# A change to a kernel

A Trainium2 kernel in Tile. Each change is traced through the code before it is run; then its result is given, and at the end why.

## The inputs

From the reference program:

~~~python
D_MODEL = 1024
BATCH = 1
SEQ = 256
DEPTH = 1
MIX_WIDTH = D_MODEL
M_HEADS = 4
M_HEAD_DIM = (MIX_WIDTH // 2) // M_HEADS
M_WIDTH = M_HEADS * M_HEAD_DIM
CONV_WIDTH = 4
CHUNK = 64
D_HEADS = 4
D_HEAD_DIM = (MIX_WIDTH // 2) // (2 * D_HEADS)
D_WIDTH = D_HEADS * 2 * D_HEAD_DIM
Q_BLOCK = 128
P_HEADS = 8
N_KEYS = 128
N_EXPERTS = N_KEYS * N_KEYS
P_TOPK = 16
P_QUERY_DIM = 256
P_HALF = P_QUERY_DIM // 2
TOKEN_BLOCK = 128
EPS = 1e-6
NEG = -1e30
N_HEADS = 8
HEAD_DIM = 64
ATTN_WIDTH = N_HEADS * HEAD_DIM
IDX_HEADS = 8
IDX_DIM = 64
TOPK_MAX = 256
CONV_CH = 512
CONV_WIDTH_2 = 31
D_FF = -(-8 * D_MODEL // (3 * 256)) * 256
N_MOD = 6
_drawn_inputs = setup_inputs
def setup_inputs(seed=0):
    out = dict(first_inputs(seed))
    for name, value in second_inputs(seed + 1).items():
        if name != "x":
            out[name + "_2"] = value
    return out
def setup_inputs(seed=0):
    import zlib
    import numpy as np
    out = dict(_drawn_inputs(seed))
    spreads = {}
    factors = {'norm1_g': 8.0,
     'conv_b': 8.0,
     'mlstm_norm_g': 8.0,
     'lambda_k1': 4.907,
     'lambda_q2': 5.778,
     'lambda_k2': 7.214,
     'diff_norm_g': 8.0,
     'norm2_g': 8.0,
     'peer_sub_keys': 2.794,
     'peer_u': 3.217,
     'peer_v': 2.68,
     'norm_mix_g_2': 4.287,
     'b_dw_2': 8.0,
     'conv_ln_g_2': 24.161,
     'conv_ln_b_2': 25.595,
     'norm_ffn_g_2': 8.0,
     'norm_final_g_2': 7.75}
    for name, (base, spread) in spreads.items():
        noise = np.random.default_rng([zlib.crc32(name.encode()), seed]).standard_normal(out[name].shape)
        drawn = base * np.exp(spread * noise) if base else spread * noise
        out[name] = __import__('jax').numpy.asarray(drawn.astype(out[name].dtype))
    for name, factor in factors.items():
        out[name] = (out[name] * factor).astype(out[name].dtype)
    return out
~~~

## The kernel

This version passes the check below. Parts that the changes do not touch are left out, as marked.

~~~python
import math
from collections import deque
from contextlib import ExitStack
import numpy as np
import concourse.bass as bass
import concourse.bacc as bacc
import concourse.tile as tile
from concourse import mybir
from concourse._compat import with_exitstack
from concourse.bass_utils import run_bass_kernel_spmd as _run
F32 = mybir.dt.float32
F32R = mybir.dt.float32r
BF = mybir.dt.bfloat16
F16 = mybir.dt.float16
U32 = mybir.dt.uint32
I32 = mybir.dt.int32
AF = mybir.ActivationFunctionType
OP = mybir.AluOpType
AX = mybir.AxisListType
PSUM = bass.MemoryType.PSUM
DRAM = bass.MemoryType.DRAM
T = 256
D = 1024
C = D // 128
EPS = 1e-6
LAM_INIT = 0.8 - 0.6 * math.exp(0.0)
MASKED = -1e30
TAKEN = -3e38
NB = 128
NPRE = 68
UTOP = 2
UKEEP = 7
TG = 16
OG = 8
RC = 16
RW = 8
GI = 8
LOADS = 9
SPLITS = 4
GSCALE = 32768.0
FA = 4
CT = "422666666664664654564455666677675764"
DE = (4, 6)
SC = (("s", "s", "a3"), ("s", "s", "a3", "a0", "a1"))
CH = "00001001221103110111101002120011"
FW = 2
PA = 7
HP = "0000001000000000100000000000000001000000"
SMALL = {}
# ... lines 50 to 56 left out
NSMALL = _o
class Kx:
    def __init__(self, ctx, tc, a, order):
        self.tc, self.nc, self.a, self.order = tc, tc.nc, a, order
        p = lambda **kw: ctx.enter_context(tc.tile_pool(**kw))
# ... lines 62 to 73 left out
        self.hi_dve = {k for k, f in zip(order, HP) if f == "1"}
        self.tasks, self.chores = [], deque()
        self.side_cycle, self.side_i = ("s",), 0
    def load(self, n, u):
        if (n, u) in self.seen:
            return
        d = self.a[n]
        u0 = u - u % 2
        k = min(2, d.shape[0] - u0)
        t = self.wraw.tile([128, 2, 1024], F32, name="raw")
        self.nc.sync.dma_start(t[:, :k], d[u0:u0 + k].rearrange("u p f -> p u f"))
        for i in range(k):
            self.raw[n, u0 + i] = t[:, i]
            self.seen.add((n, u0 + i))
    def fill(self, hi=None, lo=None):
        o = self.order
        while self.nload < min(len(o), self.pos + LOADS) and (hi is None or self.pos):
            self.load(*o[self.nload])
            self.nload += 1
        while self.nhi < min(len(o), self.pos + SPLITS + 1 if hi is None else hi):
            k = o[self.nhi]
            t = self.whip.tile([128, 1024], F32R, name="whi")
            if k in self.hi_dve:
                self.nc.vector.tensor_copy(t, self.raw[k])
            else:
                self.nc.scalar.copy(t, self.raw[k])
            self.ready[k] = t
            self.nhi += 1
        while self.nlo < min(len(o), self.pos + SPLITS if lo is None else lo):
            k = o[self.nlo]
            t = self.wlop.tile([128, 1024], F32R, name="wlo")
# ... lines 105 to 109 left out
    def w(self, n, u, fill=True):
        assert self.order[self.pos] == (n, u), (self.order[self.pos], n, u)
        if fill:
            self.fill()
        self.pos += 1
        return self.ready.pop((n, u))
    def tick(self, chores=1):
        for g in list(self.tasks):
            if next(g, self) is self:
                self.tasks.remove(g)
        for _ in range(chores):
            if self.chores:
                self.chores.popleft()()
    def drain(self):
        while self.tasks:
            self.tick(0)
    def main(self):
        return self.mainp.tile([128, 512], F32, name="m")
    def side(self):
        t = self.side_cycle[self.side_i % len(self.side_cycle)]
        self.side_i += 1
        if t == "s":
            return self.sidep.tile([128, 512], F32, name="s")
        return self.accp.tile([128, 512], F32, name=t)
    def bank(self, i):
        return self.accp.tile([128, 512], F32, name=f"a{i}")
    def sm(self, name):
        a, b = SMALL[name]
        return self.small[:, a:b]
    def mm3(self, out, w, x, start, stop):
        mm = self.nc.tensor.matmul
        kw = dict(skip_group_check=True)
        mm(out, w[0], x[0], start=start, stop=False, **kw)
        mm(out, w[0], x[1], start=False, stop=False, **kw)
        mm(out, w[1], x[0], start=False, stop=stop, **kw)
    def chunk(self, w, x, out, nk=8, off=0):
        for k in range(nk):
            s = slice(off + k * 128, off + (k + 1) * 128)
            self.mm3(out, (w[0][:, s], w[1][:, s]), (x[0][:, k], x[1][:, k]), k == 0, k == nk - 1)
    def unit(self, n, u, x):
        w = self.w(n, u)
        p = self.main()[:, :T]
        self.chunk(w, x, p)
        return p
    def units(self, n, u, x, get, fill=True):
        ws = [self.w(n, u, fill), self.w(n, u + 1, False)]
        ps = [get(i)[:, :T] for i in range(2)]
        for k in range(8):
            for w, p in zip(ws, ps):
                s = slice(k * 128, (k + 1) * 128)
                self.mm3(p, (w[0][:, s], w[1][:, s]), (x[0][:, k], x[1][:, k]), k == 0, k == 7)
        return ps
# ... lines 162 to 171 left out
        def step(n):
            if ahead:
                s = slice(n * 128, (n + 1) * 128)
                for w, p in zip(ws, outs):
                    self.mm3(p[:, :T + 2], (w[0][:, s], w[1][:, s]), (hi[:, n], lo[:, n]), n == 0, n == 7)
# ... lines 177 to 206 left out
    def settle_raw(self, i, rstd, t, scale=1.0):
        nc, p = self.nc, self.outs[i]
        b = self.normp.tile([128, 1], F32, name="stb", bufs=6)
        nc.vector.tensor_scalar(b, p[:, T:T + 1], scale, None, op0=OP.mult)
        nc.vector.tensor_tensor(t, p[:, :T], rstd, op=OP.mult)
        return t, b
    def settle(self, i, rstd, out, func=AF.Identity, scale=1.0):
        t, b = self.settle_raw(i, rstd, out, scale)
        self.nc.scalar.activation(t, t, func, bias=b, scale=scale)
    def kunit(self, n, u, x, banks, first, last):
        w = self.w(n, u)
        for i in range(8):
            s = slice(i * 128, (i + 1) * 128)
            self.mm3(banks[i // 2][:, (i % 2) * T:(i % 2 + 1) * T], (w[0][:, s], w[1][:, s]), x,
                     first and i % 2 == 0, last)
    def kpair(self, units, xs, banks, first, last):
        ws = [self.w(n, u, i == 0) for i, (n, u) in enumerate(units)]
        for b in range(4):
            for w, x, f, l in zip(ws, xs, (first, False), (False, last)):
                for i in (2 * b, 2 * b + 1):
                    s = slice(i * 128, (i + 1) * 128)
                    self.mm3(banks[b][:, (i % 2) * T:(i % 2 + 1) * T], (w[0][:, s], w[1][:, s]), x,
                             f and i % 2 == 0, l)
    def split(self, hi, lo, src):
        self.nc.scalar.copy(hi, src)
        self.nc.vector.tensor_tensor(lo, src, hi.bitcast(F32), op=OP.subtract)
    def rsqrt_start(self, v, shape, pool, eps=EPS):
        nc = self.nc
        y = pool.tile(shape, F32, name="rs_y")
        t = pool.tile(shape, F32, name="rs_t", bufs=1)
        nc.scalar.activation(t, v, AF.Ln, bias=self.eps[:shape[0]] if eps else 0.0)
        nc.scalar.activation(y, t, AF.Exp, scale=-0.5)
        return v, y, t, eps
    def rsqrt_end(self, r):
        nc = self.nc
        v, y, t, eps = r
        nc.vector.scalar_tensor_tensor(t, v, eps, y, op0=OP.add, op1=OP.mult)
        nc.vector.scalar_tensor_tensor(t, t, -0.5, y, op0=OP.mult, op1=OP.mult)
        nc.vector.scalar_tensor_tensor(y, t, 1.5, y, op0=OP.add, op1=OP.mult)
        return y
    def rsqrt(self, v, shape, pool, eps=EPS):
        return self.rsqrt_end(self.rsqrt_start(v, shape, pool, eps))
    def row_rstd(self, v, table, eps=EPS):
        r = self.rsqrt_start(v, [128, T], self.normp, eps)
        self.nc.scalar.preload_act_table_set(table)
        return self.rsqrt_end(r)
    def mean_sq(self, ps, x, c, n, pool, mat=None, scale=1.0):
        sq = pool.tile([128, T], F32, name="sq", tag="sq")
        self.nc.scalar.activation(sq, x, AF.Square, scale=scale)
        self.nc.tensor.matmul(ps, self.mean_d if mat is None else mat, sq, start=c == 0, stop=c == n - 1)
    def modulated(self, rstd, gain, shift):
        nc = self.nc
        hi, lo = self.pair()
        ts = []
        self.fill(self.pos + 3, self.nlo)
        for c in range(9):
            if c < 8:
                t = self.normp.tile([128, T], F32, name="mdt", bufs=2)
# ... lines 265 to 274 left out
    def pair(self):
        return [self.normp.tile([128, 8, T], F32R, name=n) for n in ("hi", "lo")]
    def lnexp(self):
        self.nc.scalar.preload_act_table_set("natural_log_exp_and_others")
    def top16(self, groups):
        v = self.nc.vector
        for s, w, val, idx in groups:
            v.max(val[:, 0:8], s)
        for s, w, val, idx in groups:
            v.max_index(idx[:, 0:8], val[:, 0:8], s)
        for s, w, val, idx in groups:
            v.match_replace(w, val[:, 0:8], s, TAKEN)
        for s, w, val, idx in groups:
            v.max(val[:, 8:16], w)
        for s, w, val, idx in groups:
            v.max_index(idx[:, 8:16], val[:, 8:16], w)
    def mod_chunk(self, i, u, w, pool):
        junk = pool.tile([128, 1024], BF, name="junk", bufs=1)
        self.nc.vector.scalar_tensor_tensor(junk, w, 0.5, self.silu_c[i], op0=OP.mult, op1=OP.mult,
                                            accum_out=self.mod[i][:, u:u + 1])
    def mod_chores(self, seq, pool, ahead, queue, first=None):
        raw = {}
        def load(j, queue=queue):
            if j < len(seq):
                i, u = seq[j]
                raw[j] = pool.tile([128, 1024], F32, name="mraw", tag="mraw", bufs=ahead)
                queue.dma_start(raw[j], self.c_rows(i) if u is None else self.a[("ada_w", "w_ada")[i]][u])
        def one(j):
            i, u = seq[j]
            if u is None:
                self.silu_c[i] = pool.tile([128, D], F32, name="silu", bufs=1)
                self.silu_vec(i, raw.pop(j))
            else:
                self.mod_chunk(i, u, raw.pop(j), pool)
            load(j + ahead)
# ... lines 310 to 312 left out
    def mod_bias(self, i, c0, c1):
        m = self.mod[i]
        b = self.sm("ada_b" if i == 0 else "b_ada")
        self.nc.vector.tensor_tensor(m[:, c0:c1], m[:, c0:c1], b[:, c0:c1], op=OP.add)
    def make_gain(self, j, scale, g):
        o = self.gain[:, 8 * j:8 * j + 8]
        self.nc.vector.scalar_tensor_tensor(o, scale, 1.0, g, op0=OP.add, op1=OP.mult)
        return o
    def c_rows(self, i):
        c = self.a[("c", "c_2")[i]]
        return bass.AP(tensor=c.tensor, offset=c.offset, ap=[[0, 128], [1, D]])
    def silu_vec(self, i, c):
        nc, t = self.nc, self.silu_c[i]
        nc.scalar.activation(t, c, AF.Tanh, scale=0.5)
        nc.vector.scalar_tensor_tensor(t, t, 1.0, c, op0=OP.add, op1=OP.mult)
    def setup(self):
        nc, a, const = self.nc, self.a, self.const
        self.eps = const.tile([128, 1], F32, name="eps")
        nc.vector.memset(self.eps, EPS)
        self.one = const.tile([128, 1], F32, name="one")
        nc.vector.memset(self.one, 1.0)
        self.mean_d = const.tile([128, 128], F32, name="mean_d")
        nc.vector.memset(self.mean_d, 1.0 / D)
        self.gain = const.tile([128, 32], F32, name="gain")
        self.mean_c = const.tile([128, 128], F32, name="mean_c")
        nc.vector.memset(self.mean_c, 1.0 / 512)
        io = const.tile([128, 128], F32, name="io")
        nc.gpsimd.iota(io, pattern=[[1, 128]], base=0, channel_multiplier=-1, allow_small_or_imprecise_dtypes=True)
        self.ident = const.tile([128, 128], F32, name="ident")
        nc.vector.tensor_scalar(self.ident, io, 0.0, None, op0=OP.is_equal)
        self.cmask = const.tile([128, 128], F32, name="cmask")
        nc.vector.tensor_scalar(self.cmask, io, 0.0, MASKED, op0=OP.is_gt, op1=OP.mult)
    def setup_rows(self, pool):
        nc = self.nc
        self.rowone = pool.tile([128, 4, 4], F32, name="rowone")
        nc.vector.memset(self.rowone, 0.0)
        self.rowmean = pool.tile([128, 4, 4], F32, name="rowmean")
# ... lines 350 to 353 left out
        self.sel = pool.tile([4, 4, 128], F32, name="sel")
# ... lines 355 to 357 left out
        self.zrow = pool.tile([4, T], F32, name="zrow")
        nc.vector.memset(self.zrow, 0.0)
        self.orow = pool.tile([4, T], F32, name="orow")
        nc.vector.memset(self.orow, 1.0)
    def token_major(self, n, x, dst, chores, each=None):
        ps = [self.bank(0), self.bank(1)]
        for u in range(4):
            w = self.w(n, u)
            for i in range(2):
                k = 2 * u + i
                for tt in range(2):
                    s = slice(tt * 128, (tt + 1) * 128)
                    m = slice(i * 512, (i + 1) * 512)
                    self.mm3(ps[tt], (x[0][:, k, s], x[1][:, k, s]), (w[0][:, m], w[1][:, m]), k == 0, k == 7)
                if each:
                    each(k)
            if u < 3:
                self.tick(next(chores))
        for tt in range(2):
            self.nc.scalar.copy(dst[:, tt], ps[tt])
        self.tick(next(chores))
    def block1_mix(self):
        nc, tc, a = self.nc, self.tc, self.a
        self.mod = [self.const.tile([128, 48], F32, name=f"mod{i}") for i in range(2)]
        mt = self.mod[0]
        with ExitStack() as ctx:
            big = ctx.enter_context(tc.tile_pool(name="b1", bufs=1))
            tmp = ctx.enter_context(tc.tile_pool(name="b1t", bufs=2))
# ... lines 386 to 388 left out
            craw = tmp.tile([128, D], F32, name="mraw", bufs=2)
            nc.sync.dma_start(craw, self.c_rows(0))
            self.silu_c[0] = tmp.tile([128, D], F32, name="silu", bufs=1)
# ... lines 392 to 394 left out
            held = [big.tile([128, 8, T + 2], F32, name=f"hold{j}") for j in range(4)]
            hold = [t.rearrange("p k t -> p (k t)")[:, :2048].rearrange("p (u f) -> p u f", u=2) for t in held]
            wg = big.tile([128, 8, 36], F32, name="wgate")
            lq = big.tile([128, 4, 64], F32, name="lq")
            def sc_load(j):
                t = self.wraw.tile([128, 2, 1024], F32, name="raw")
                nc.sync.dma_start(t, pair(8 + 2 * j))
                return t
# ... lines 403 to 431 left out
            xs = big.tile([128, 8, T], F32, name="xs", tag="yhi")
            wgh = big.tile([128, 8, 36], F32R, name="wgate_h")
            wgl = big.tile([128, 8, 36], F32R, name="wgate_l")
            self.split(wgh, wgl, wg)
            def scaled(j):
                for c in range(2 * j, min(2 * j + 2, 8)):
                    nc.vector.scalar_tensor_tensor(xs[:, c], self.x[:, c], gn[:, c:c + 1], rstd,
                                                   op0=OP.mult, op1=OP.mult)
# ... lines 440 to 458 left out
            R = lambda n: big.tile([4, T], F32, name=n)
# ... lines 460 to 462 left out
            acol = big.tile([128, 2, 4], F32, name="acol")
            gr = self.side()
            def gate(k):
                self.mm3(gr[:36, :T], (wgh[:, k], wgl[:, k]), (hi[:, k], lo[:, k]), k == 0, k == 7)
            def gates():
# ... lines 468 to 485 left out
                nc.vector.tensor_copy(acol, p[:, :8].rearrange("p (s h) -> p s h", s=2))
            self.token_major("w_mv", h, vm, iter([0] * 4), gate)
            self.chores.extend(self.mod_chores([(0, u) for u in range(16, 40)], tmp, 2, nc.sync))
            self.tasks.append(gates())
            self.tick(0)
            qk = [heads(hold[1][:, i]) for i in range(2)]
            cw, cb = self.sm("conv_w"), self.sm("conv_b")
            nT, so = (heads(hold[2][:, i]) for i in range(2))
            yhi = big.tile([128, 8, T], F32R, name="yhi", tag="yhi")
            ylo = big.tile([128, 8, T], F32R, name="ylo")
            rden = self.bank(2)
            def conv(p, ch, dst):
                ac = tmp.tile([128, T], F32, name="cacc", bufs=2)
                nc.scalar.activation(ac, p, AF.Identity, scale=cw[:, ch * 4 + 3:ch * 4 + 4], bias=cb[:, ch:ch + 1])
                for d in range(1, 4):
                    nc.vector.scalar_tensor_tensor(ac[:, d:], p[:, :T - d], cw[:, ch * 4 + 3 - d:ch * 4 + 4 - d],
                                                   ac[:, d:], op0=OP.mult, op1=OP.add)
                yield
                th = tmp.tile([128, T], F32, name="cth")
                nc.scalar.activation(th, ac, AF.Tanh, scale=0.5)
                yield
                nc.vector.scalar_tensor_tensor(dst, th, 1.0, ac, op0=OP.add, op1=OP.mult)
            def mlstm(hd):
# ... lines 509 to 514 left out
                Dw = tmp.tile([128, 2, T], F32, name="Dw", bufs=2)
# ... lines 516 to 545 left out
                sq = tmp.tile([128, T], F32, name="sq1", tag="sq")
                nc.scalar.copy(nT[:, hd], pn[:, :T])
                nc.scalar.activation(sq, nT[:, hd], AF.Square)
                yield
                nc.tensor.matmul(rden[:4, T:], self.rowmean[:, hd], sq, start=False, stop=hd == 3,
# ... lines 551 to 564 left out
                hg = big.tile([128, 4], F32, name="hg")
                nc.vector.tensor_scalar(hg, self.sm("mlstm_norm_g"), 0.5, None, op0=OP.mult)
                yield
                for i in range(4):
# ... lines 569 to 571 left out
                    nc.tensor.matmul(pb, self.sel[:, i], rd, start=True, stop=True)
                    nc.vector.scalar_tensor_tensor(nT[:, i], nT[:, i], hg[:, i:i + 1], pb, op0=OP.mult, op1=OP.mult)
            ch = iter([int(n) for n in CH])
            self.side_cycle = SC[0]
            for u in range(8):
                p = self.unit("w_mqk", u, h)
                self.tasks.append(conv(p, (u % 2) * 4 + u // 2, qk[u % 2][:, u // 2]))
                if u % 2 == 1:
                    self.tasks.append(mlstm(u // 2))
                self.tick(next(ch))
            lam = big.tile([128, 2], F32, name="lam")
            lj = tmp.tile([128, T], F32, name="lj", tag="sq")[:, :64]
# ... lines 584 to 587 left out
            nlam = big.tile([128, 1], F32, name="nlam")
            nc.vector.tensor_tensor(nlam, lam[:, 1:2], lam[:, 0:1], op=OP.subtract)
            nc.vector.tensor_scalar(nlam, nlam, LAM_INIT, None, op0=OP.subtract)
            dg = big.tile([128, 1], F32, name="dg")
            nc.vector.tensor_scalar(dg, self.sm("diff_norm_g"), 1.0 - LAM_INIT, None, op0=OP.mult)
            self.token_major("w_dv", h, vd, ch)
            qd, oT = (heads(hold[3][:, i]) for i in range(2))
            kd = [big.tile([128, 2, T], F32, name=f"kd{i}") for i in range(2)]
# ... lines 596 to 598 left out
            def diff(hd, tt):
                ns = 128 * (tt + 1)
                t0 = tt * 128
                yield
                if tt:
                    yield
                p = self.side().rearrange("p (a s) -> p a s", a=2)
                for i in range(2):
                    nc.tensor.matmul(p[:, i, :ns], qd[:, hd, t0:t0 + 128], kd[hd % 2][:, i, :ns],
                                     start=i == 0, stop=True, skip_group_check=True)
                S = tmp.tile([128, 2, T], F32, name="S", bufs=3)
                mx = tmp.tile([128, 2], F32, name="mx", bufs=4)
                Z = tmp.tile([128, 2], F32, name="Z", bufs=4)
                nc.vector.tensor_tensor(S[:, :, t0:ns], p[:, :, t0:ns],
                                        self.cmask[:, None].to_broadcast([128, 2, 128]), op=OP.add)
                if tt:
                    nc.scalar.copy(S[:, :, :t0], p[:, :, :t0])
                nc.vector.tensor_reduce(mx, S[:, :, :ns], axis=AX.X, op=OP.max, negate=True)
                yield
                for i in range(2):
                    nc.scalar.activation(S[:, i, :ns], S[:, i, :ns], AF.Exp, bias=mx[:, i:i + 1],
                                         accum_out=Z[:, i:i + 1])
                yield
                nc.vector.reciprocal(Z, Z)
                nc.vector.tensor_tensor(Z[:, 1:2], Z[:, 1:2], nlam, op=OP.mult)
                nc.scalar.mul(S[:, 1, :ns], S[:, 1, :ns], Z[:, 1:2])
                nc.vector.scalar_tensor_tensor(S[:, 0, :ns], S[:, 0, :ns], Z[:, 0:1], S[:, 1, :ns],
                                               op0=OP.mult, op1=OP.add)
                yield
                pt = self.side()
                for s in range(tt + 1):
                    nc.tensor.transpose(pt[:, s * 128:(s + 1) * 128], S[:, 0, s * 128:(s + 1) * 128], self.ident)
                aT = tmp.tile([128, 2, 128], F32, name="aT", bufs=2)
                nc.scalar.copy(aT[:, :tt + 1], pt[:, :ns].rearrange("p (s t) -> p s t", t=128))
                yield
                po = self.side()
                for s in range(tt + 1):
                    nc.tensor.matmul(po[:, :128], vd[:, s, hd * 128:(hd + 1) * 128], aT[:, s],
                                     start=s == 0, stop=s == tt)
                nc.scalar.copy(oT[:, hd, t0:t0 + 128], po[:, :128])
            osq = heads(hold[0][:, 0])
            def diff_end(hs, wait):
                for _ in range(wait):
                    yield
                sq = [osq[:, i] for i in hs]
                for i, q in zip(hs, sq):
                    nc.scalar.activation(q, oT[:, i], AF.Square)
                yield
                pr = self.side()
                for i, q in zip(hs, sq):
                    nc.tensor.matmul(pr[:4, :T], self.rowmean[:, i], q, start=i == hs[0], stop=i == hs[-1])
                yield
                f = self.rsqrt(pr[:4, :T], [4, T], tmp)
                yield
                for i in hs:
                    pb = self.side()[:, :T]
                    nc.tensor.matmul(pb, self.sel[:, i], f, start=True, stop=True)
                    od = tmp.tile([128, T], F32, name="od")
                    nc.vector.scalar_tensor_tensor(od, oT[:, i], dg, pb, op0=OP.mult, op1=OP.mult)
                    self.split(yhi[:, 4 + i], ylo[:, 4 + i], od)
            for u in range(8):
                p = self.unit("w_dqk", u, h)
                hd = u // 2
                if u % 2 == 0:
                    nc.scalar.mul(qd[:, hd], p, 0.125)
                else:
                    for i in range(2):
                        r = slice(64 * i, 64 * i + 64)
                        nc.scalar.copy(kd[hd % 2][r, i], p[r])
                    self.tasks += [diff(hd, 0), diff(hd, 1)]
                self.tick(next(ch))
            self.tasks += [diff_end((0, 1, 2), DE[0]), diff_end((3,), DE[1])]
            for u in range(4):
                p = self.unit("w_mo", u, h)
                nc.scalar.activation(so[:, u], p, AF.Tanh, scale=0.5)
                self.tick(next(ch))
                nc.vector.scalar_tensor_tensor(nT[:, u], so[:, u], 1.0, nT[:, u], op0=OP.add, op1=OP.mult)
                self.split(yhi[:, u], ylo[:, u], nT[:, u])
            self.lnexp()
            self.side_cycle = ("s",)
            banks = [self.bank(i) for i in range(4)]
            for k in range(4):
                self.kunit("w_out", k, (yhi[:, k], ylo[:, k]), banks, k == 0, False)
                self.tick(next(ch))
            for k in range(4, 6):
                self.kunit("w_out", k, (yhi[:, k], ylo[:, k]), banks, False, False)
                self.tick(next(ch))
            self.drain()
            while self.chores:
# ... lines 688 to 690 left out
            gn = self.make_gain(1, mt[:, 32:40], self.sm("norm2_g"))
            self.kpair([("w_out", k) for k in (6, 7)], [(yhi[:, k], ylo[:, k]) for k in (6, 7)], banks, False, True)
            xg = [big.tile([128, 8, T + 2], F32R, name=f"xg{j}", tag=f"hold{2 + j}") for j in range(2)]
            sq = heads(hold[1].rearrange("p u f -> p (u f)"))
# ... lines 695 to 697 left out
    def peer(self):
# ... lines 699 to 701 left out
        big = ctx.enter_context(tc.tile_pool(name="pb", bufs=1))
        actp = ctx.enter_context(tc.tile_pool(name="pact", bufs=NPRE + 1))
        drp = ctx.enter_context(tc.tile_pool(name="pdr", bufs=1, space=DRAM))
        c1 = ExitStack()
        pz = c1.enter_context(tc.tile_pool(name="pz", bufs=1))
        ig = pz.tile([128, 2, T, 2], F16, name="ig")
# ... lines 708 to 710 left out
        pk = c2.enter_context(tc.tile_pool(name="pk", bufs=1))
        c2a = ExitStack()
        pkk = c2a.enter_context(tc.tile_pool(name="pkk", bufs=1))
        keys = pkk.tile([128, 16, 128], F32, name="keys")
# ... lines 715 to 717 left out
        qp0 = pk.tile([128, 2, T], F32, name="qp0")
# ... lines 719 to 721 left out
        for i in range(2):
            acts[i] = actp.tile([128, T], F32, name="act")
            self.settle(2 + i, rstd, acts[i], AF.Gelu)
        gd = drp.tile([128, T // TG, 128, TG], F32, name="gd")
        def U(b):
            p = self.unit("peer_u", b, h)
            acts[b] = t = actp.tile([128, T], F32, name="act")
            nc.scalar.activation(t, p, AF.Gelu)
        pre = deque(range(2, NPRE))
        with c2:
            pkt = c2a.enter_context(tc.tile_pool(name="pkt", bufs=2))
            sx = [pk.tile([128, 8, 2, 16], U32, name=f"sx{i}") for i in range(2)]
            fx = [pk.tile([128, 8, 16], U32, name=f"fx{i}") for i in range(2)]
            fv = [pk.tile([128, 8, 16], F32, name=f"fv{i}") for i in range(2)]
            pick = pk.tile([128, 16, 8, 16], BF, name="pick")
            identb = pk.tile([128, 128], BF, name="identb")
            nc.scalar.copy(identb, self.ident)
            def topk(hd, qp):
                ps = [self.side(), self.side()]
# ... lines 741 to 745 left out
                sv_ = [pkt.tile([128, 2, 16], F32, name=f"sv{i}") for i in range(2)]
                grp = []
                for tt in range(2):
                    for i in range(2):
                        w = pkt.tile([128, 128], F32, name=f"tkw{tt}{i}", bufs=1)
                        grp.append((ps[tt][:, i * 128:(i + 1) * 128], w, sv_[tt][:, i], sx[tt][:, hd, i]))
                self.top16(grp)
                yield
                grp = []
                for tt in range(2):
                    cf = pkt.tile([128, 80], F32, name=f"cand{tt}", bufs=1)
# ... lines 757 to 762 left out
                    w = pkt.tile([128, 80], F32, name=f"cw{tt}", bufs=1)
                    grp.append((cf, w, fv[tt][:, hd], fx[tt][:, hd]))
                self.top16(grp)
            self.tasks.append(topk(0, qp0))
            for hd in range(1, 8):
                qp = pkt.tile([128, 2, T], F32, name="qp", bufs=2)
                if hd == 1:
                    for i, p in enumerate(self.units("w_query", 2, h, lambda i: self.bank(2 + i), False)):
                        nc.scalar.copy(qp[:, i], p)
                        self.tick()
                for i in range(2 if hd > 1 else 0):
                    p = self.unit("w_query", 2 * hd + i, h)
                    nc.scalar.copy(qp[:, i], p)
                    self.tick()
                self.tasks.append(topk(hd, qp))
                if hd == 3:
# ... lines 779 to 788 left out
            pf_ = c2.enter_context(tc.tile_pool(name="pf", bufs=1))
            pft = c2.enter_context(tc.tile_pool(name="pft", bufs=2))
            posT = pf_.tile([128, 2, T], F32, name="posT")
            sxT = pf_.tile([128, 2, T], BF, name="sxT")
            def finish():
                g = [pf_.tile([128, 8, 16], F32, name=f"g{tt}") for tt in range(2)]
                pf = [pf_.tile([128, 2, 8, 16], F32, name=f"pf{tt}") for tt in range(2)]
                sxf = [pf_.tile([128, 2, 8, 16], F32, name=f"sxf{tt}") for tt in range(2)]
# ... lines 797 to 800 left out
                for tt in range(2):
                    pi = pft.tile([128, 2, 8, 16], U32, name="pi")
# ... lines 803 to 805 left out
                    rm = pft.tile([128, 2, 8, 16], F32, name="rm")
# ... lines 807 to 809 left out
                    gm = pft.tile([128, 8, 16], F32, name="gm")
# ... lines 811 to 816 left out
                for tt in range(2):
                    gz = pft.tile([128, 8], F32, name="gz")
# ... lines 819 to 836 left out
                slot = pf_.tile([128, T], F32, name="slot")
# ... lines 838 to 841 left out
                for a0 in range(0, 16, FA):
                    cur = []
                    for a in range(a0, a0 + FA):
# ... lines 845 to 847 left out
                        t = pft.tile([128, 2 * T], BF, name="hit", bufs=2 * FA)
# ... lines 849 to 866 left out
        with ExitStack() as c3:
            pg = c3.enter_context(tc.tile_pool(name="pg", bufs=1))
            pgt = c3.enter_context(tc.tile_pool(name="pgt", bufs=2))
            iob = pg.tile([128, 128], F16, name="iob")
# ... lines 871 to 874 left out
            def spread(c):
                if c < T // RC:
                    sh = [128, 2, RC * 2, RW]
                    rep[c] = t = pgt.tile(sh, F16, name="rep")
                    s = ig[:, :, c * RC:(c + 1) * RC].rearrange("p k t j -> p k (t j)")
                    nc.scalar.copy(t, s[:, :, :, None].to_broadcast(sh))
            def onehots(og):
# ... lines 882 to 886 left out
                o = pgt.tile([128, OG, 2, 128], F16, name="o")
                go = pgt.tile([128, OG, 2, 128], F16, name="go")
# ... lines 889 to 897 left out
            for og in range(T // OG):
# ... lines 899 to 901 left out
                if og % (TG // OG) == 0:
                    stg = pgt.tile([128, 128, TG], F32, name="stg")
# ... lines 904 to 917 left out
        with ExitStack() as c4:
            pv = c4.enter_context(tc.tile_pool(name="pv", bufs=2))
            seq = [(0, None)] + [(0, u) for u in range(40, 48)] + [(1, None)] + [(1, u) for u in range(48)]
            gts = {}
            def gload(i):
                if i * GI < NB:
                    gts[i] = gt = pv.tile([128, 8 * (T + 2)], F32, name="gt")[:, :8 * T].rearrange(
                        "p (g e) -> p g e", g=T // TG)
                    (nc.gpsimd if i < 2 else nc.scalar).dma_start(gt, gd[:, :, i * GI:(i + 1) * GI].rearrange("p g i t -> p g (i t)"))
            wts = {}
            def w_mult(b):
                if b >= NB:
                    return
                t = acts[b]
                gv = gts[b // GI][:, :, (b % GI) * TG:(b % GI + 1) * TG]
                tv = t.rearrange("p (g t) -> p g t", t=TG)
                nc.vector.tensor_tensor(tv, tv, gv, op=OP.mult)
                if b % GI == GI - 1:
                    gload(b // GI + 2)
            def w_hi(b):
                if b < NB:
                    wts[b] = pv.tile([128, T], F32R, name="wh", bufs=4)
                    nc.scalar.copy(wts[b], acts[b])
            def w_lo(b):
                if b < NB:
                    wl = pv.tile([128, T], F32R, name="wl", bufs=3)
                    nc.vector.tensor_tensor(wl, acts.pop(b), wts[b].bitcast(F32), op=OP.subtract)
                    wts[b] = (wts[b], wl)
# ... lines 946 to 970 left out
            f2 = pv.tile([128, 8], F32, name="f2", bufs=1)
            nc.vector.scalar_tensor_tensor(f2, fg, 1.0 / D, fg, op0=OP.mult, op1=OP.mult)
            fmean = pv.tile([128, 8, 128], F32, name="fmean", tag="mraw", bufs=2)
# ... lines 974 to 982 left out
            xg = [pv.tile([128, 8, T + 2], F32R, name=f"xg{j}", tag="gt") for j in range(2)]
            self.ps_x = self.residual(banks, mt[:, 40:48],
                                      [actp.tile([128, T], F32, name="act") for _ in range(9)], fmean,
                                      ([("w_u", i) for i in range(4)], gn, m1[:, 0:8], xg))
            self.v1 = self.normp.tile([128, T], F32, name="v1")
            nc.scalar.copy(self.v1, self.ps_x[:, :T])
            ms = actp.tile([128, T], F32, name="act")
# ... lines 990 to 993 left out
    def block2(self):
# ... lines 995 to 997 left out
        with ExitStack() as ctx:
            big = ctx.enter_context(tc.tile_pool(name="b2", bufs=1))
            tmp = ctx.enter_context(tc.tile_pool(name="b2t", bufs=2))
# ... lines 1001 to 1004 left out
            dw = big.tile([128, 124], F32, name="dw")
            nc.scalar.mul(dw, self.sm("w_dw"), 0.5)
            bd = self.sm("b_dw")
            hlb = big.tile([128, 4], F32, name="hlb")
            nc.scalar.mul(hlb, self.sm("conv_ln_b"), 0.5)
            hgm = big.tile([128, 8], F32, name="hgm")
            nc.scalar.mul(hgm, mt[:, 16:24], 0.5)
            qi = big.tile([128, 4, T], F32, name="qi", tag="qi")
            ki = big.tile([128, 2, T], F32, name="ki")
            nc.gpsimd.memset(ki[64:, 0], 0.0)
            nc.gpsimd.memset(ki[:64, 1], 0.0)
            wic = big.tile([128, 2, 8], F32, name="wic")
            score = big.tile([128, 2, T], F32, name="score")
            dist = big.tile([128, 2, T], F32, name="dist")
            nc.gpsimd.iota(dist, pattern=[[128, 2], [-1, T]], base=0, channel_multiplier=1,
                           allow_small_or_imprecise_dtypes=True)
            wiT = big.tile([8, T], F32, name="wiT")
            def weights():
                yield
                p = self.side()
                for tt in range(2):
                    nc.tensor.transpose(p[:, tt * 8:tt * 8 + 8], wiT[:, tt * 128:(tt + 1) * 128], self.ident[:8, :8])
                nc.vector.tensor_copy(wic, p[:, :16].rearrange("p (a b) -> p a b", a=2))
            def index(c, tt):
# ... lines 1029 to 1035 left out
                rl = tmp.tile([128, 2, T], F32, name="rl")
# ... lines 1037 to 1045 left out
            def select():
# ... lines 1047 to 1053 left out
                for r in range(8):
                    m8 = [tmp.tile([128, 8], F32, name=f"m8{tt}") for tt in range(2)]
# ... lines 1056 to 1071 left out
            PAD = 30
            z = big.tile([128, 4, PAD + T], F32, name="z")
            nc.gpsimd.memset(z[:, :, :PAD], 0.0)
            zc = big.tile([128, 4, T], F32, name="zc")
            zb = []
            def tap(c, k):
                w = dw[:, c * 31 + k:c * 31 + k + 1]
                zp = zb[c % 2][:, (c // 2) * T:(c // 2 + 1) * T]
                if k == 0:
                    nc.vector.tensor_scalar(zp, z[:, c, 0:T], w, bd[:, c:c + 1], op0=OP.mult, op1=OP.add)
                else:
                    nc.vector.scalar_tensor_tensor(zp, z[:, c, k:k + T], w, zp, op0=OP.mult, op1=OP.add)
            done = []
            lg, lb = self.sm("conv_ln_g"), self.sm("conv_ln_b")
            def ln():
# ... lines 1087 to 1094 left out
                sq = big.tile([128, 4, T], F32, name="lsq", tag="qi")
# ... lines 1096 to 1108 left out
                th = big.tile([128, 4, PAD + T], F32, name="lth", tag="z")[:, :, :T]
# ... lines 1110 to 1115 left out
                ch = big.tile([128, 4, PAD + T], F32R, name="ch", tag="z")[:, :, :T]
                nc.scalar.copy(ch, zc)
                yield
                cl = big.tile([128, 4, T], F32R, name="cl", tag="qi")
# ... lines 1120 to 1127 left out
            for c in range(4):
                sg = tmp.tile([128, T], F32, name="sg")
# ... lines 1130 to 1166 left out
            q2 = big.tile([128, 4, T], F32, name="q2", tag="q2")
            k2 = [big.tile([128, 2, T], F32, name=f"k2_{i}") for i in range(4)]
# ... lines 1169 to 1171 left out
            v2 = big.tile([128, 2, 512], F32, name="v2")
            gates = big.tile([128, 16, T], F32, name="gates")
            aT2 = big.tile([128, 4, T], F32, name="aT2")
            ah = big.tile([128, 4, T], F32R, name="ah")
            al = big.tile([128, 4, T], F32R, name="al")
            def attn(hp, tt):
# ... lines 1178 to 1180 left out
                S = tmp.tile([128, 2, T], F32, name="S2", bufs=4)
                mx = tmp.tile([128, 2], F32, name="mx2", bufs=4)
                Z = tmp.tile([128, 2], F32, name="Z2", bufs=4)
# ... lines 1184 to 1196 left out
                aT = tmp.tile([128, 2, 2, 128], F32, name="aTt", bufs=3)
# ... lines 1198 to 1265 left out
            xg = [big.tile([128, 8, T + 2], F32R, name=f"xg{j}") for j in range(2)]
# ... lines 1267 to 1272 left out
        with ExitStack() as ctx:
            big = ctx.enter_context(tc.tile_pool(name="f2", bufs=1))
            tmp = ctx.enter_context(tc.tile_pool(name="f2t", bufs=5))
            rstd = self.row_rstd(self.ps_x[:, :T], "exp_and_others")
            h = self.modulated(rstd, gn, mt[:, 24:32])
            hgf = big.tile([128, 8], F32, name="hgf")
            nc.scalar.mul(hgf, mt[:, 40:48], 0.5)
            nf = a["w_ffn_out"].shape[0]
            fg = big.tile([128, 2, 512], F32, name="fg")
            act = {}
            def ffn_out(j):
                self.kunit("w_ffn_out", j, act.pop(j), banks, j == 0, j == nf - 1)
            raw = [[tmp.tile([128, T], F32, name=f"st{k}", bufs=2) for k in range(3)] for _ in range(2)]
            bias = []
            for j in range(2):
                t, b = self.settle_raw(2 * j, rstd, raw[j][0])
                bias.append((b, self.settle_raw(2 * j + 1, rstd, raw[j][1])[1]))
                self.fill(self.pos + 4 + j, self.pos + 4 + j)
                half = self.normp.tile([128, 1], F32, name="stb", bufs=6)
                nc.vector.tensor_scalar(half, b, 0.5, None, op0=OP.mult)
                nc.scalar.activation(raw[j][2], t, AF.Tanh, bias=half, scale=0.5)
                nc.scalar.activation(t, t, AF.Identity, bias=b)
            self.fill(self.pos + 6, self.pos + 6)
            for j in range(nf):
                sa = tmp.tile([128, T], F32, name="sa")
                if j < 2:
                    p, q, th = raw[j]
                else:
                    if j == 2:
                        p, q = self.units("w_ffn_in", 4, h, lambda i: self.side(), False)
                    else:
                        p = self.unit("w_ffn_in", 2 * j, h)
                    th = sa
                    nc.scalar.activation(th, p, AF.Tanh, scale=0.5)
                nc.vector.scalar_tensor_tensor(sa, th, 1.0, p, op0=OP.add, op1=OP.mult)
                if j > 2:
                    q = self.unit("w_ffn_in", 2 * j + 1, h)
                if j < 2:
                    nc.vector.scalar_tensor_tensor(sa, q, bias[j][1], sa, op0=OP.add, op1=OP.mult)
                else:
                    nc.vector.tensor_tensor(sa, q, sa, op=OP.mult)
                act[j] = tuple(tmp.tile([128, T], F32R, name=n) for n in ("fh", "fl"))
                self.split(*act[j], sa)
                if j == 3:
                    banks = [self.bank(i) for i in range(4)]
                if j == 2:
                    self.fill()
# ... lines 1320 to 1329 left out
            z = big.tile([128, 2, 2, 512], F32, name="z")
            ss = [big.tile([128, 2], F32, name=f"ss{i}") for i in range(2)]
# ... lines 1332 to 1338 left out
            for i in range(2):
                for tt in range(2):
                    junk = tmp.tile([128, 512], F32, name="junk", bufs=2)
                    nc.scalar.activation(junk, tok[tt][i], AF.Square, scale=1.0 / 32, accum_out=ss[i][:, tt:tt + 1])
            for tt, i in ((0, 0), (1, 0), (0, 1)):
                nc.vector.tensor_tensor(z[:, tt, i], tok[tt][i], fg[:, i], op=OP.mult)
            ms = tmp.tile([128, 2], F32, name="ms")
# ... lines 1346 to 1356 left out
def unit_order():
    o = []
    add = lambda n, us: o.extend((n, u) for u in us)
    add("w_mv", range(4))
    add("w_mqk", range(8))
    add("w_dv", range(4))
    add("w_dqk", range(8))
    add("w_mo", range(4))
# ... lines 1365 to 1389 left out
def body(ctx, tc, a, out):
    ctx.enter_context(tc.manual_schedule())
    kx = Kx(ctx, tc, a, unit_order())
    kx.out = out
    kx.x = kx.const.tile([128, 8, T], F32, name="x")
    kx.small = kx.const.tile([128, NSMALL], F32, name="small")
    kx.block1_mix()
    kx.peer()
    kx.block2()
def _cols(w):
    k, n = w.shape
    return w.reshape(k // 128, 128, n // 128, 128).transpose(2, 1, 0, 3).reshape(n // 128, 128, k)
def _vec(v):
    return v.reshape(-1, 128).T
def prepare(**i):
    i = {k: np.asarray(v) for k, v in i.items()}
    w = i["w_in"][0]
    o = {}
    mq, mk, mv, mo, mi, mf, dq, dk, dv = np.split(
        w, [512, 1024, 1536, 2048, 2052, 2056, 2568, 3080], axis=1)
    def inter(a, b):
        a, b = _cols(a), _cols(b)
        return np.stack([a, b], axis=1).reshape(-1, 128, a.shape[2])
    def tokmaj(a):
        return a.reshape(4, 2, 128, 512).transpose(0, 2, 1, 3).reshape(4, 128, 1024)
    def half(a):
        return a.reshape(4, 128, 4, 2, 128).transpose(2, 1, 3, 0, 4).reshape(4, 128, 1024)
# ... lines 1417 to 1422 left out
    o["w_gate"] = g.reshape(8, 128, 36).transpose(1, 0, 2)
    o["w_dqk"], o["w_dv"] = inter(dq, dk), tokmaj(dv)
    o["w_mqk"], o["w_mv"], o["w_mo"] = inter(mq, mk), tokmaj(mv), _cols(mo)
    o["w_out"] = i["w_out"][0].reshape(8, 128, 1024)
    o["lam"] = np.concatenate([i["lambda_q1"], i["lambda_k1"], i["lambda_q2"], i["lambda_k2"]], axis=0)
# ... lines 1428 to 1431 left out
    w = i["w_in_2"][0]
    q, k, v, qi, ki, wi, ua, ug, ga, gb = np.split(
        w, [512, 1024, 1536, 2048, 2112, 2120, 2632, 3144, 4168], axis=1)
    o["w_qi"] = _cols(np.concatenate([qi, ki, wi, np.zeros((D, 56), np.float32)], axis=1))
# ... lines 1436 to 1444 left out
    def put(name, v):
        a, b = SMALL[name]
        s[:v.shape[0], a:b] = v
# ... lines 1448 to 1467 left out
def build(arrays, dbg=()):
    nc = bacc.Bacc("TRN2", target_bir_lowering=False, num_devices=1)
    a = {n: nc.dram_tensor("in_" + n, v.shape, mybir.dt.from_np(v.dtype), kind="ExternalInput").ap()
         for n, v in arrays.items()}
    out = nc.dram_tensor("out_y", [T // 128, 128, D], F32, kind="ExternalOutput").ap()
    a["dbg"] = {n: nc.dram_tensor("out_" + n, s, F32, kind="ExternalOutput").ap() for n, s in dbg}
    with tile.TileContext(nc) as tc:
        body(tc, a, out)
    if not nc.is_finalized():
        nc.finalize()
    return nc
def kernel(**inputs):
    arrays = prepare(**inputs)
    nc = build(arrays)
    r = _run(nc, [{"in_" + n: v for n, v in arrays.items()}], core_ids=[0])
    y = r.results[0]["out_y"]
    return np.ascontiguousarray(y).reshape(1, T, D)
~~~

## The check

Each version is built for the chip and then run in the instruction-level simulator with its race detector on. The run must end, and the outputs must be finite and agree with the reference within bounds. A version can fail by a data race, a semaphore race, a deadlock, NaN or inf, wrong values, a read of memory that it has not written, or a refusal by the build. The simulator fills memory that was never written with NaN and refuses most reads of bytes that still belong to an earlier tile. Tile gives a tile its slot at its first write; tiles of one tag take their slots in the order in which the code first writes them, while other ready work may be reordered; a deadlock over slots is found when the kernel is built.

## Change 1, to the kernel above

~~~diff
--- before.py
+++ after.py
@@ -42,7 +42,7 @@
 CT = "422666666664664654564455666677675764"
 DE = (4, 6)
 SC = (("s", "s", "a3"), ("s", "s", "a3", "a0", "a1"))
-CH = "00001001221103110111101002120011"
+CH = "000101010102010020111211122210"
 FW = 2
 PA = 7
 HP = "0000001000000000100000000000000001000000"
@@ -573,12 +573,35 @@
                     nc.vector.scalar_tensor_tensor(nT[:, i], nT[:, i], hg[:, i:i + 1], pb, op0=OP.mult, op1=OP.mult)
             ch = iter([int(n) for n in CH])
             self.side_cycle = SC[0]
+            vb = [self.bank(0), self.bank(1)]
+            def values(u):
+                w = self.w("w_dv", u)
+                for i in range(2):
+                    for tt in range(2):
+                        s, m = slice(tt * 128, (tt + 1) * 128), slice(i * 512, (i + 1) * 512)
+                        k = 2 * u + i
+                        self.mm3(vb[tt], (hi[:, k, s], lo[:, k, s]), (w[0][:, m], w[1][:, m]), k == 0, k == 7)
+                if u == 3:
+                    for tt in range(2):
+                        nc.scalar.copy(vd[:, tt], vb[tt])
+            def so_unit(u):
+                p = self.unit("w_mo", u, h)
+                nc.scalar.activation(so[:, u], p, AF.Tanh, scale=0.5)
+            def y_head(u):
+                nc.vector.scalar_tensor_tensor(nT[:, u], so[:, u], 1.0, nT[:, u], op0=OP.add, op1=OP.mult)
+                self.split(yhi[:, u], ylo[:, u], nT[:, u])
             for u in range(8):
                 p = self.unit("w_mqk", u, h)
                 self.tasks.append(conv(p, (u % 2) * 4 + u // 2, qk[u % 2][:, u // 2]))
                 if u % 2 == 1:
                     self.tasks.append(mlstm(u // 2))
                 self.tick(next(ch))
+                if 0 < u < 5:
+                    values(u - 1)
+                elif 4 < u < 7:
+                    so_unit(u - 5)
+                if 0 < u < 7:
+                    self.tick(next(ch))
             lam = big.tile([128, 2], F32, name="lam")
             lj = tmp.tile([128, T], F32, name="lj", tag="sq")[:, :64]
             for i in range(2):
@@ -590,7 +613,6 @@
             nc.vector.tensor_scalar(nlam, nlam, LAM_INIT, None, op0=OP.subtract)
             dg = big.tile([128, 1], F32, name="dg")
             nc.vector.tensor_scalar(dg, self.sm("diff_norm_g"), 1.0 - LAM_INIT, None, op0=OP.mult)
-            self.token_major("w_dv", h, vd, ch)
             qd, oT = (heads(hold[3][:, i]) for i in range(2))
             kd = [big.tile([128, 2, T], F32, name=f"kd{i}") for i in range(2)]
             for i in range(2):
@@ -668,12 +690,11 @@
                     self.tasks += [diff(hd, 0), diff(hd, 1)]
                 self.tick(next(ch))
             self.tasks += [diff_end((0, 1, 2), DE[0]), diff_end((3,), DE[1])]
-            for u in range(4):
-                p = self.unit("w_mo", u, h)
-                nc.scalar.activation(so[:, u], p, AF.Tanh, scale=0.5)
+            for u in (2, 3):
+                so_unit(u)
                 self.tick(next(ch))
-                nc.vector.scalar_tensor_tensor(nT[:, u], so[:, u], 1.0, nT[:, u], op0=OP.add, op1=OP.mult)
-                self.split(yhi[:, u], ylo[:, u], nT[:, u])
+                y_head(u - 2)
+                y_head(u)
             self.lnexp()
             self.side_cycle = ("s",)
             banks = [self.bank(i) for i in range(4)]
@@ -1358,10 +1379,13 @@
     o = []
     add = lambda n, us: o.extend((n, u) for u in us)
     add("w_mv", range(4))
-    add("w_mqk", range(8))
-    add("w_dv", range(4))
+    light = [("w_dv", i) for i in range(4)] + [("w_mo", i) for i in range(2)]
+    for u in range(8):
+        add("w_mqk", (u,))
+        if 0 < u < 7:
+            o.append(light[u - 1])
     add("w_dqk", range(8))
-    add("w_mo", range(4))
+    add("w_mo", (2, 3))
     add("w_out", range(8))
     pre = deque(range(NPRE))
     for hd in range(8):
~~~

### Trace

1. Hunks in order.
- `CH` goes from 32 to 30 digits.
- The `w_mqk` loop gains `vb` (accp tags a0, a1), `values` (writes vb, then vd), `so_unit` (writes so, a view of hold[2]), `y_head` (nT, yhi, ylo), and a second tick for u=1..6.
- `token_major("w_dv", ...)` goes, with its four ticks.
- The `w_mo` loop shrinks from u=0..3 to u=2,3, so two ticks go. Each trip now calls `y_head` twice.
- `unit_order` interleaves w_dv 0..3 and w_mo 0,1 with w_mqk.
- `DE`, `SC`, `HP`, `LOADS` and `SPLITS` keep their values.

2. Are there enough digits in `CH`? New use of `next(ch)`: w_mqk 8+6=14, w_dqk 8 makes 22, w_mo 2 makes 24, kunit 4+2 makes 30. The string has 30 digits. The old code used 8+4+8+4+6=30 of 32, so two digits were spare in the printed lines. The iterator does not run out there.

3. Does the order match the assertion in `w`? Calls run mqk0, mqk1, dv0, mqk2, dv1, mqk3, dv2, mqk4, dv3, mqk5, mo0, mqk6, mo1, mqk7, dqk0..7, mo2, mo3, out0. The list appends `light[u - 1]` after mqk u for u=1..6, then w_dqk, then w_mo (2,3). Every entry agrees. w_out stays at index 28, so later `HP` positions keep their units.

4. Do interleaved pairs need more raw slots? Loads reach index pos+8, while the lo splits already issued reach pos+2, so live tiles cover six indices. The pairs are mqk01 (4-5), dv01 (6-8), mqk23 (7-9), dv23 (10-12), mqk45 (11-13), mo01 (14-16), mqk67 (15-17). Window 5..10 touches 4 tiles, 8..13 touches 4, 12..17 touches 4, 16..21 touches 4. The contiguous order also reaches 4 when the window starts on the second half of a pair. At pos 0 both orders load 5 tiles. The demand does not grow.

5. Do the held banks collide with side tiles? `vb` is first written at u=1 and copied out at u=4. During that span `side_cycle` is `SC[0]` = s, s, a3, and `rden` is bank 2. Tags a0 and a1 are not drawn by `side`. The Trainium skill's PSUM page says `first_mm` clears the bits of a whole 2 KiB bank; here k==0 occurs once per bank (u=0, i=0), and that group alone owns its bank. The operands match `token_major`: hi/lo slices stationary, 512 columns moving, k from 0 to 7. Both vd halves are written before `diff` reads them. The placement of vd and the body of `gates` are left out.

6. `so_unit(0)` and `so_unit(1)` write so at u=5,6. Is so used as scratch by mlstm? Its middle lines are left out, so this stays undecided. Its `p` is read at once by Tanh on ScalarE, which may read PSUM.

7. Is nT normalised before `y_head`? mlstm(3) starts at the u=7 tick. It formerly had 1+4+8+1=14 steps before the first nT product; now it has 1+8+1=10. Two of its yields are printed and others are left out, so the printed lines do not decide whether ten steps suffice.

8. Conv and mlstm keep their list order. conv(u) is appended before mlstm, and each tick advances both once. The extra ticks widen the spacing between successive heads, from 2 ticks to 4. The handoff from conv to the same head's mlstm is unaffected.

9. The removed w_mo ticks also drive `diff_end`. Its step count for hs=(0,1,2), wait=`DE[0]`=4:
- steps 1 to 4: the four waiting yields
- step 5: `nc.scalar.activation(q, oT[:, i], AF.Square)`, yield
- step 6: `pr = self.side()` and the rowmean matmuls, yield
- step 7: `f = self.rsqrt(...)`, yield
- step 8: `self.split(yhi[:, 4 + i], ylo[:, 4 + i], od)`.

So rows 4, 5 and 6 of yhi and ylo are written on the eighth tick after the append.

10. How many ticks precede the first reader, `self.kunit("w_out", k, (yhi[:, k], ylo[:, k]), ...)` with k=4? In the old code, w_mo gave 4 and kunit k=0..3 gave 4, making 8: the split was issued just before kunit 4. In the new code, `for u in (2, 3)` gives ticks 1 and 2, and kunit k=0,1,2,3 give 3, 4, 5, 6. Kunit 4 is then emitted with `diff_end` standing after step 6, where only pr exists. Tick 7 follows kunit 4 and does the rsqrt; kunit 5 is emitted; tick 8 then writes rows 4, 5 and 6. Kunits 4 and 5 both read rows that nothing has yet written.

11. Could another writer fill those rows? `y_head(u)` writes rows 0..3 only: u=2 gives 0 and 2, u=3 gives 1 and 3. `self.drain()` comes after kunit 5, too late. ylo is a fresh tile named "ylo". yhi shares tag "yhi" with xs, so its unwritten rows still hold the bytes of an earlier tile. Dependency tracking follows program order: it cannot make a reader wait for a writer that comes later in the code, and would only hold the later split behind the read.

12. Do the other tail reads hold? diff(3,1) takes its step 1 at the last w_dqk tick and writes oT in step 7; diff_end((3,)) with wait 6 squares at its step 7, which is diff step 8, so that is in order. Row 7 is read by `kpair` after the drain, as is row 6. Rows 0..3 are all written before kunit 0.

13. Weighing: the unseen yields of mlstm might give wrong values in nT. The fault in steps 9 to 11 rests on printed lines alone and holds on every schedule: w_out units 4 and 5 read yhi and ylo rows before their first write. The forecast is a refused or flagged read of memory never written or still belonging to xs, ahead of any output comparison; NaN reaching the banks is the less likely label.

Verdict before the run: it reads memory that it has not written, or goes out of bounds (chance of passing: 3 in 100).

### Result

The version read memory that it had not written, or went out of bounds.

~~~text
RuntimeError: Attempt to read data for sbuf tensor yhi_392 (id: 98) accessed memory that's potentially conflicting with
  - xs_209 (line 432, id: 57)
~~~

## Trying a fix

Steps 9 to 11 found it: the refused read is of yhi_392, still holding xs_209 through tag "yhi". Two missing w_mo ticks must return. Four zero-chore ticks at the removed token_major also restore mlstm(3)'s lead, the doubt of step 7; `DE` alone would square oT too early.

~~~diff
--- before.py
+++ after.py
@@ -614,4 +614,6 @@
             dg = big.tile([128, 1], F32, name="dg")
             nc.vector.tensor_scalar(dg, self.sm("diff_norm_g"), 1.0 - LAM_INIT, None, op0=OP.mult)
+            for _ in range(4):
+                self.tick(0)
             qd, oT = (heads(hold[3][:, i]) for i in range(2))
             kd = [big.tile([128, 2, T], F32, name=f"kd{i}") for i in range(2)]
@@ -694,4 +696,5 @@
                 so_unit(u)
                 self.tick(next(ch))
+                self.tick(0)
                 y_head(u - 2)
                 y_head(u)
~~~

Four ticks now precede kunit 0 and eight precede kunit 4, so rows 4 to 6 are written first. mlstm(3) gets 15 steps before the first nT product, against 14 originally. `CH` still supplies exactly 30 digits. The remaining risks are left-out mlstm lines that use so as scratch, and the shifted side rotation over s and a3; both weigh less than the restored order. Chance of passing: 80 in 100.

The patched version passed the check.

The run confirms that the order now holds in the simulator; the patched version was not run on a chip. The tail ticks cure the fault. "must return" is too strong: by the printed counts, two `self.tick(0)` calls inside the kunit loop before k=4 would also put the split of rows 4 to 6 ahead of kunit 4 (not run). The four ticks before `qd, oT` guard left-out mlstm lines, a guess that no run tested alone. They give up spacing: no unit is issued between them.

## Why change 1 failed

The deciding rule is in the code and the checker: a row that a matmul multiplies must be written through its own tile, and earlier in program order than it is read. Before the change the eight ticks, four from `w_mo` and four from kunit, kept the split ahead of its first reader. A chip would be harmed too (not run): the emitted program multiplies old `xs` values and unwritten `ylo` bytes into the `w_out` banks.

The trace in hindsight. The forecast was right, and steps 9 to 11 decided it.

Steps 6 and 7 rested on left-out mlstm lines and said so; step 5 left the placement of vd and the body of `gates` open. The results do not settle whether ten steps suffice for mlstm(3). The patched version does not keep that reduced count: it gives 15 before the first `y_head`.

To carry over. When a change removes or moves `tick` calls in a kernel whose generators advance by ticks, recount the ticks between each task's append and the first reader of what it writes, against the steps the generator needs, including wait constants such as `DE` that stayed unchanged.
